# Moving the gate phase's token-side Strassen-Winograd sums from VectorE to GpSimd, interleaved with the spills of V

A Trainium2 kernel in raw Bass, reviewed for correctness before it was run.

## The reference

~~~python
import jax, jax.numpy as jnp
from jax import lax
import numpy as np
D_MODEL = 1024
BATCH = 1
SEQ = 1024
DEPTH = 2
N_A = DEPTH // 2
N_B = DEPTH - N_A
RET_HEADS = 4
RET_QK_DIM = D_MODEL // RET_HEADS
RET_V_DIM = 2 * D_MODEL // RET_HEADS
RET_CHUNK = 128
ROPE_BASE = 10000.0
RET_IN_WIDTH = 2 * RET_HEADS * RET_QK_DIM + 2 * RET_HEADS * RET_V_DIM
FOX_HEADS = 16
FOX_HEAD_DIM = D_MODEL // FOX_HEADS
Q_BLOCK = 128
FORGET_BIAS_CENTER = 2.0
D_FF = 4 * D_MODEL
EPS = 1e-6
MAX_POS_OFFSET = 4096
kernel_name = "yoco_retention_forgetting_attention_adaln"
def rms_norm(x, gain):
    xf = x.astype(jnp.float32)
    y = xf * lax.rsqrt(jnp.mean(xf * xf, axis=-1, keepdims=True) + EPS)
    return (y * gain.astype(jnp.float32)).astype(x.dtype)
def ada_modulate(x, gain, shift, scale):
    return rms_norm(x, gain) * (1 + scale[:, None, :]) + shift[:, None, :]
def rotary(x, positions):
    half = x.shape[-1] // 2
    inv_freq = ROPE_BASE ** (-jnp.arange(half, dtype=jnp.float32) / half)
    ang = positions.astype(jnp.float32)[..., None] * inv_freq
    cos = jnp.cos(ang)[:, :, None, :]
    sin = jnp.sin(ang)[:, :, None, :]
    xf = x.astype(jnp.float32)
    x1, x2 = xf[..., :half], xf[..., half:]
    out = jnp.concatenate([x1 * cos - x2 * sin, x1 * sin + x2 * cos], axis=-1)
    return out.astype(x.dtype)
def retention(q, k, v, gammas):
    B, S, H, Dk = q.shape
    Dv = v.shape[-1]
    C = RET_CHUNK
    NC = S // C
    dt = q.dtype
    k = k * (Dk ** -0.5)
    qc = q.reshape(B, NC, C, H, Dk).transpose(1, 0, 3, 2, 4)
    kc = k.reshape(B, NC, C, H, Dk).transpose(1, 0, 3, 2, 4)
    vc = v.reshape(B, NC, C, H, Dv).transpose(1, 0, 3, 2, 4)
    log_g = jnp.log(gammas.astype(jnp.float32))
    idx = jnp.arange(C, dtype=jnp.float32)
    rel = idx[:, None] - idx[None, :]
    intra_decay = jnp.where(rel >= 0, jnp.exp(log_g[:, None, None] * jnp.maximum(rel, 0.0)), 0.0)
    q_decay = jnp.exp(log_g[:, None] * (idx + 1.0))
    k_decay = jnp.exp(log_g[:, None] * (C - 1.0 - idx))
    chunk_decay = jnp.exp(log_g * C)
    scores = jnp.einsum('nbhqd,nbhkd->nbhqk', qc, kc) * intra_decay
    intra = jnp.einsum('nbhqk,nbhkv->nbhqv', scores.astype(dt), vc).astype(jnp.float32)
    def step(state, inp):
        q_i, k_i, v_i = inp
        cross = jnp.einsum('bhqd,bhdv->bhqv', q_i.astype(jnp.float32), state) * q_decay[None, :, :, None]
        upd = jnp.einsum('bhkd,bhkv->bhdv', (k_i.astype(jnp.float32) * k_decay[None, :, :, None]),
                         v_i.astype(jnp.float32))
        return state * chunk_decay[None, :, None, None] + upd, cross
    state0 = jnp.zeros((B, H, Dk, Dv), jnp.float32)
    _, cross = lax.scan(step, state0, (qc, kc, vc))
    out = intra + cross
    return out.transpose(1, 0, 3, 2, 4).reshape(B, S, H, Dv).astype(dt)
def retention_mixer(h, positions, w_in, norm_gain, w_out, gammas):
    B, S, _ = h.shape
    proj = h @ w_in
    qk_w = RET_HEADS * RET_QK_DIM
    v_w = RET_HEADS * RET_V_DIM
    q, k, v, g = jnp.split(proj, [qk_w, 2 * qk_w, 2 * qk_w + v_w], axis=-1)
    q = rotary(q.reshape(B, S, RET_HEADS, RET_QK_DIM), positions)
    k = rotary(k.reshape(B, S, RET_HEADS, RET_QK_DIM), positions)
    v = v.reshape(B, S, RET_HEADS, RET_V_DIM)
    y = retention(q, k, v, gammas)
    y = rms_norm(y, norm_gain).reshape(B, S, v_w)
    return (jax.nn.silu(g) * y) @ w_out
def shared_kv(x, c_act, kv_norm_gain, kv_w_ada, kv_b_ada, kv_w, forget_bias, k_norm_gain):
    B, S, D = x.shape
    shift, scale = jnp.split(c_act @ kv_w_ada + kv_b_ada, 2, axis=-1)
    h = ada_modulate(x, kv_norm_gain, shift, scale)
    kvf = h @ kv_w
    k, v, f = jnp.split(kvf, [D, 2 * D], axis=-1)
    k = rms_norm(k.reshape(B, S, FOX_HEADS, FOX_HEAD_DIM), k_norm_gain)
    v = v.reshape(B, S, FOX_HEADS, FOX_HEAD_DIM)
    log_f = jax.nn.log_sigmoid(f.astype(jnp.float32) + forget_bias.astype(jnp.float32))
    f_cum = jnp.cumsum(log_f, axis=1)
    return k, v, f_cum
def forgetting_attention(q, k, v, f_cum):
    B, S, H, Dh = q.shape
    NB = S // Q_BLOCK
    scale = Dh ** -0.5
    k_pos = jnp.arange(S)
    fk = f_cum.transpose(0, 2, 1)
    qb = q.reshape(B, NB, Q_BLOCK, H, Dh).transpose(1, 0, 3, 2, 4)
    fq = fk.reshape(B, H, NB, Q_BLOCK).transpose(2, 0, 1, 3)
    def block(args):
        q_blk, fq_blk, blk = args
        logits = jnp.einsum('bhqd,bkhd->bhqk', q_blk, k).astype(jnp.float32) * scale
        logits = logits + fq_blk[..., None] - fk[:, :, None, :]
        q_pos = blk * Q_BLOCK + jnp.arange(Q_BLOCK)
        causal = k_pos[None, :] <= q_pos[:, None]
        logits = jnp.where(causal, logits, -jnp.inf)
        p = jax.nn.softmax(logits, axis=-1).astype(v.dtype)
        return jnp.einsum('bhqk,bkhd->bqhd', p, v)
    out = lax.map(block, (qb, fq, jnp.arange(NB)))
    return out.transpose(1, 0, 2, 3, 4).reshape(B, S, H, Dh)
def fox_mixer(h, k, v, f_cum, w_in, q_norm_gain, w_out):
    B, S, D = h.shape
    q, og = jnp.split(h @ w_in, 2, axis=-1)
    q = rms_norm(q.reshape(B, S, FOX_HEADS, FOX_HEAD_DIM), q_norm_gain)
    y = forgetting_attention(q, k, v, f_cum).reshape(B, S, D)
    return (jax.nn.sigmoid(og) * y) @ w_out
def sq_relu_mlp(h, w1, w2):
    return jnp.square(jax.nn.relu(h @ w1)) @ w2
def setup_inputs(seed: int = 0) -> dict:
    key = jax.random.key(seed)
    ks = jax.random.split(key, 24)
    f32 = jnp.float32
    D = D_MODEL
    def w(k, shape, fan_in, s=1.0):
        return jax.random.normal(k, shape, f32) * (s * fan_in ** -0.5)
    def gain(k, shape):
        return 1.0 + 0.02 * jax.random.normal(k, shape, f32)
    x = jax.random.normal(ks[0], (BATCH, SEQ, D), f32)
    c = jax.random.normal(ks[1], (BATCH, D), f32)
    offset = jax.random.randint(ks[2], (BATCH, 1), 0, MAX_POS_OFFSET, dtype=jnp.int32)
    positions = offset + jnp.arange(SEQ, dtype=jnp.int32)[None, :]
    return {
        "x": x,
        "c": c,
        "positions": positions,
        "norm_mix_gain": gain(ks[3], (DEPTH, D)),
        "norm_mlp_gain": gain(ks[4], (DEPTH, D)),
        "w_ada": w(ks[5], (DEPTH, D, 6 * D), D, 0.5),
        "b_ada": 0.02 * jax.random.normal(ks[6], (DEPTH, 6 * D), f32),
        "w_mlp_in": w(ks[7], (DEPTH, D, D_FF), D),
        "w_mlp_out": w(ks[8], (DEPTH, D_FF, D), D_FF),
        "ret_w_in": w(ks[9], (N_A, D, RET_IN_WIDTH), D),
        "ret_norm_gain": gain(ks[10], (N_A, RET_HEADS, RET_V_DIM)),
        "ret_w_out": w(ks[11], (N_A, RET_HEADS * RET_V_DIM, D), RET_HEADS * RET_V_DIM),
        "kv_norm_gain": gain(ks[12], (D,)),
        "kv_w_ada": w(ks[13], (D, 2 * D), D, 0.5),
        "kv_b_ada": 0.02 * jax.random.normal(ks[14], (2 * D,), f32),
        "kv_w": w(ks[15], (D, 2 * D + FOX_HEADS), D),
        "forget_bias": FORGET_BIAS_CENTER + 0.1 * jax.random.normal(ks[16], (FOX_HEADS,), f32),
        "k_norm_gain": gain(ks[17], (FOX_HEAD_DIM,)),
        "fox_w_in": w(ks[18], (N_B, D, 2 * D), D),
        "q_norm_gain": gain(ks[19], (N_B, FOX_HEAD_DIM)),
        "fox_w_out": w(ks[20], (N_B, D, D), D),
    }
def reference(x, c, positions, norm_mix_gain, norm_mlp_gain, w_ada, b_ada, w_mlp_in, w_mlp_out,
              ret_w_in, ret_norm_gain, ret_w_out, kv_norm_gain, kv_w_ada, kv_b_ada, kv_w,
              forget_bias, k_norm_gain, fox_w_in, q_norm_gain, fox_w_out):
    c_act = jax.nn.silu(c)
    gammas = 1.0 - jnp.power(2.0, -5.0 - jnp.arange(RET_HEADS, dtype=jnp.float32))
    k_sh = v_sh = f_sh = None
    for layer in range(DEPTH):
        if layer == N_A:
            k_sh, v_sh, f_sh = shared_kv(x, c_act, kv_norm_gain, kv_w_ada, kv_b_ada, kv_w,
                                         forget_bias, k_norm_gain)
        ada = c_act @ w_ada[layer] + b_ada[layer]
        sh1, sc1, g1, sh2, sc2, g2 = jnp.split(ada, 6, axis=-1)
        h = ada_modulate(x, norm_mix_gain[layer], sh1, sc1)
        if layer < N_A:
            mix = retention_mixer(h, positions, ret_w_in[layer], ret_norm_gain[layer],
                                  ret_w_out[layer], gammas)
        else:
            j = layer - N_A
            mix = fox_mixer(h, k_sh, v_sh, f_sh, fox_w_in[j], q_norm_gain[j], fox_w_out[j])
        x = x + g1[:, None, :] * mix
        h = ada_modulate(x, norm_mlp_gain[layer], sh2, sc2)
        x = x + g2[:, None, :] * sq_relu_mlp(h, w_mlp_in[layer], w_mlp_out[layer])
    return x
_drawn_inputs = setup_inputs
def setup_inputs(seed=0):
    import zlib
    import numpy as np
    out = dict(_drawn_inputs(seed))
    spreads = {}
    factors = {'norm_mix_gain': 7.494,
     'norm_mlp_gain': 4.746,
     'ret_norm_gain': 8.0,
     'kv_norm_gain': 31.413,
     'kv_b_ada': 8.0,
     'forget_bias': 8.0,
     'k_norm_gain': 32.922,
     'q_norm_gain': 32.906}
    for name, (base, spread) in spreads.items():
        noise = np.random.default_rng([zlib.crc32(name.encode()), seed]).standard_normal(out[name].shape)
        drawn = base * np.exp(spread * noise) if base else spread * noise
        out[name] = __import__('jax').numpy.asarray(drawn.astype(out[name].dtype))
    for name, factor in factors.items():
        out[name] = (out[name] * factor).astype(out[name].dtype)
    return out
~~~

## The kernel before

This version passed the check below.

Parts that the change does not touch are left out, as marked.

~~~python
from contextlib import ExitStack
import numpy as np
import concourse.bass as bass
from concourse import mybir
ALU = mybir.AluOpType
ACT = mybir.ActivationFunctionType
AX = mybir.AxisListType
F32 = mybir.dt.float32
F32R = mybir.dt.float32r
BF16 = mybir.dt.bfloat16
I32 = mybir.dt.int32
P = 128
D = 1024
S = 1024
KT = D // P
HALF = 512
RET_HEADS = 4
RET_DK = D // RET_HEADS
RET_DV = 2 * D // RET_HEADS
VT = RET_DV // P
FOX_HEADS = 16
FOX_DH = D // FOX_HEADS
EPS = 1e-6
MASK = -1e30
W_QK, W_V = 0, 8
W_RET = 16
W_MLP0 = 24
W_FK, W_FV = 28, 32
W_FQ, W_OG = 36, 40
W_FOX = 44
W_MLP1 = 48
A_QK, A_V, A_MLP0 = 8, 24, 56
A_FK, A_FF, A_FV, A_FQ, A_OG, A_MLP1, A_OUT = 60, 68, 69, 85, 93, 101, 105
D_RET, D_MLP0, D_FOX, D_MLP1, D_END = 0, 64, 80, 112, 128
RING_RET, RING_MLP, RING_FOX = (4, 6, 2, 5), (4, 5, 6, 7), (0, 1, 2, 3)
H_SHIFT = (0, 24, 96, 48, 72)
Z_RET, Z_MLP0, Z_FOX, Z_MLP1 = 0, 32, 36, 52
ZR_MLP1 = 36
E_QK, E_V, E_FK, E_FV, E_FQ, E_OG = 16, 80, 80, 112, 112, 144
T_V, T_G, T_FK, T_FV, T_FQ = 16, 144, 272, 272, 336
ADA0, ADA1, ADAKV = 0, 48, 96
ADA_GROUPS = ((2,), (3,), (4,), (5,), (6,), (7,), (8,), (9,), (10,), (11,), (12,), (13,))
class Tally:
    def __init__(self, sem):
        self.sem, self.n, self.run = sem, 0, 0
    def add(self, ins):
        ins.then_inc(self.sem, 1)
        self.n += 1
        return self.now()
# ... lines 50 to 58 left out
def build(nc, x, vec_a, vec_b, forget_bias, positions, w_ada, kv_w_ada, w_mlp_in, w_mlp_out, ret_w_in,
          ret_w_out, kv_w, fox_w_in, fox_w_out, ret_decay, out):
    with ExitStack() as ctx:
        def sem(name):
            return ctx.enter_context(nc.semaphore(name))
        def sb(name, shape, dt=F32):
            return ctx.enter_context(nc.sbuf_tensor(name, shape, dt))
        def region(nbytes, *layouts):
            base, sets = nc.sbuf_base, []
            for layout in layouts:
                with ExitStack() as scope:
                    sets.append([scope.enter_context(nc.sbuf_tensor(n, s, d)) for n, s, d in layout])
# ... lines 71 to 155 left out
        ps = ctx.enter_context(nc.psum_tensor("ps", [P, 4, 2, HALF], F32))
# ... lines 157 to 176 left out
        def scratch(name, shape):
            return nc.dram_tensor(name, shape, F32, kind="Internal").ap()
# ... lines 179 to 251 left out
        C = 2 * P
        KT_BANK = (7, 4, 5)
        fox_blocks = [(hf, b, max(P * b, HALF * hf), HALF * (hf + 1) - max(P * b, HALF * hf))
                      for hf, order in ((0, (0, 1, 2, 3)), (1, (0, 1, 7, 2, 6, 3, 5, 4))) for b in order]
        NF = len(fox_blocks)
# ... lines 257 to 296 left out
        T_SLOT = 4
        FIRST_ROOTS = 3
        LAST_OG_ORDER, LAST_OG_FREE = (1, 4, 7, 2, 0, 3, 5, 6), 4
        V_ORDER, FV_ORDER = (0, 1, 2, 3, 4, 5, 6, 7), (2, 3, 4, 5, 6, 7, 0, 1)
        SLABS = (8, 6)
        NS, NP = len(SLABS), 7 * len(SLABS)
        P_OF = [(b, i) for b in range(NS) for i in range(7)]
        ADDS = (((0, 0),), ((0, 0),), ((0, 1),), ((1, 1),), ((1, 0), (1, 1)), ((0, 1),), ((1, 0),))
        RING_X = 4
        FIRST_SRC = (1, 2, 4, 1, 2, 4)
# ... lines 307 to 320 left out
        NE = len(ring_of)
        SRC_LOADS = [sum(t == src for t, _, _ in src_of) for src in range(5)]
# ... lines 323 to 334 left out
        N_MID, N_ADD = n_mid, n_add
# ... lines 336 to 346 left out
        PROD_A = (A11, A12, A11, S1, A21, A12, A22)
        SUMS = ((S1, A21, A22, ALU.add), (A21, A11, A21, ALU.subtract), (A11, S1, A11, ALU.subtract),
                (A12, A12, A11, ALU.subtract))
        SUM_OF = {3: 0, 4: 1, 2: 2, 5: 3}
        ADA_WIDE = 64
# ... lines 352 to 357 left out
        NQ = 14
        PAIRS_BEFORE, T_SUMS = (0, 8, 22), (10, 13, 13)
# ... lines 360 to 365 left out
        def raw_loaded(ph, q):
            return 16 * ((PAIRS_BEFORE[ph] + q) // 2) + 16
        def quarter(hf, kh):
            return (slice(None), slice(4 * kh, 4 * kh + 4), half(hf))
        def raw_part(q, m, first, count):
# ... lines 371 to 406 left out
        NG = 8
        FIRST_HI = (("w", 0), ("t", 0), ("t", 1), ("w", 1), ("t", 2), ("w", 2), ("t", 3), ("w", 3))
        FIRST_LO = (("w", 0), ("t", 1), ("w", 1), ("t", 0), ("t", 2), ("w", 2), ("t", 3), ("w", 3))
        FIRST_GATE = (("t", 0), ("t", 2), ("t", 1), ("w", 0), ("w", 1), ("w", 2), ("t", 3), ("w", 3))
        def first_at(ph, what, order):
            return 4 * (PAIRS_BEFORE[ph] + ph) + (order if ph else FIRST_GATE).index(what) + 1
        def t_split(ph, i, order=FIRST_LO):
            return first_at(ph, ("t", i), order)
        def in_split(ph, q, b, order=FIRST_LO):
            return first_at(ph, ("w", b), order) if q == 0 else 4 * (PAIRS_BEFORE[ph] + ph + q) + b + 5
        def t_summed(ph, n):
            return 4 * PAIRS_BEFORE[ph] + sum(T_SUMS[:ph]) + n
        def in_summed(ph, q, n):
# ... lines 420 to 437 left out
        def _(sp):
# ... lines 439 to 498 left out
            for n in range(4):
                sp.dma_start(x_quarter(n // 2, n % 2), xT[quarter(n // 2, n % 2)]).then_inc(x_moved[n], 16)
            for i in range(3):
                for j in range(2):
# ... lines 503 to 525 left out
            for n in range(4):
                sp.dma_start(xT[quarter(n // 2, n % 2)], x_quarter(n // 2, n % 2)).then_inc(x_moved[n], 16)
            with sp.Fori(1, RET_HEADS) as h:
                for j in range(2):
                    load_pair(h * 2 + (W_RET + j), j, out_pair(ret_w_out, h * 512, j))
            def mlp_loads(base, layer, d_end):
                for j in range(2):
                    load_pair(base + j, j, in_pair(w_mlp_in[layer], 256 * j))
                def spill_x(hf, kh):
                    sp.wait_ge(d_free, d_end - 16 + 8 * hf + 4 * kh + 5)
                    sp.dma_start(x_quarter(hf, kh), xT[quarter(hf, kh)]).then_inc(x_moved[2 * hf + kh], 16)
                def load_in(q):
                    if q < 2:
# ... lines 539 to 543 left out
                def reload_x(hf, kh):
                    sp.dma_start(xT[quarter(hf, kh)], x_quarter(hf, kh)).then_inc(x_moved[2 * hf + kh], 16)
                spill_x(0, 0)
                spill_x(0, 1)
# ... lines 548 to 610 left out
                for j in range(2):
                    load_pair(g * 2 + (W_FOX + j), j, out_pair(fox_w_out, g * 512, j))
                for h in range(9) if g == 0 else range(9, FOX_HEADS):
                    if h == 0:
                        sp.wait_ge(h_part_free, 1)
                        for dst, src in head_parts(1)[:4]:
                            sp.dma_start(dst, src).then_inc(second_qk_loaded, 16)
                    save_max(h)
            mlp_loads(W_MLP1, 1, D_MLP1)
            for t in range(8):
                if t in (5, 7):
                    sp.wait_ge(out_copied, t // 2 - 1)
                else:
                    sp.wait_ge(a_free, A_OUT + (t if t < 5 else 5) + 1)
                sp.dma_start(out[t * P:(t + 1) * P, :], out_stage[:, t, :]).then_inc(out_done, 16)
            sp.wait_ge(out_done, 16 * 8)
        @block.gpsimd
        def _(pool):
            for t in range(3):
                pool.dma_start(xin[t], x[t * P:(t + 1) * P, :]).then_inc(stage_dma[t], 16)
            nc.gpsimd.memset(ident[:], 0.0).then_inc(const_ready, 1)
            nc.gpsimd.memset(ident_b[:], 0.0).then_inc(const_ready, 1)
            nc.gpsimd.memset(mask_b[:], 0.0).then_inc(const_ready, 1)
            pool.wait_ge(const_ready, 3)
            for m in (ident, ident_b):
                if m is ident_b:
                    for t in range(3, 8):
                        pool.dma_start(xin[t], x[t * P:(t + 1) * P, :]).then_inc(stage_dma[t], 16)
                    pool.dma_start(misc[:, 4, :].bitcast(I32), positions.partition_broadcast(P)).then_inc(pos_loaded, 16)
                nc.gpsimd.affine_select(out=m[:], in_=m[:], compare_op=ALU.not_equal, fill=1.0, base=0,
                                        pattern=[[-1, P]], channel_multiplier=1).then_inc(const_ready, 1)
            nc.gpsimd.affine_select(out=mask_b[:], in_=mask_b[:], compare_op=ALU.is_ge, fill=MASK, base=0,
                                    pattern=[[-1, P]], channel_multiplier=1).then_inc(const_ready, 1)
            def wait_run(waited, value):
                pool.wait_ge(const_ready, 6)
                pool.wait_ge(waited, value)
            def spill(slot, dst, waited, value):
                wait_run(waited, value)
                pool.dma_start(dst, stage[:, slot, :]).then_inc(stage_dma[slot], 16)
            def spill_v(dst, unit, a_base, order):
                for n in range(4):
                    slot = T_SLOT + n % 2
                    wait_run(a_free, unit * 8 + (a_base + 2 * n + 2))
                    rows = dst[order[2 * n] * P:(order[2 * n] + 2) * P, bass.ds(unit * HALF, HALF)]
                    pool.dma_start(rows.rearrange("(b p) n -> p b n", p=P),
                                   stage[:, slot, :].rearrange("p (b n) -> p b n", n=HALF))\
                        .then_inc(stage_dma[slot], 16)
            def sum_squares(a):
                for hf in range(2):
                    squares_before, sums_before = 16 * a - 8 + 8 * hf, 13 * (a - 1) + 7 * hf
                    for k in range(1, 8 - hf):
                        pool.wait_ge(sq_ready, squares_before + k + 1)
                        if k > 1:
                            pool.wait_ge(sq_used, sums_before + k - 1)
                        before = squared[:, 0, half(hf)] if k == 1 else rstd[:, half(hf)]
                        nc.gpsimd.tensor_tensor(rstd[:, half(hf)], before, squared[:, k % 2, half(hf)], ALU.add)\
                            .then_inc(sq_used, 1)
            with pool.Fori(0, 4) as i:
                for j in range(4):
                    spill(j, qk_s[bass.ds(i * 4 + j, 1)].rearrange("a p n -> p (a n)"),
                          rot_done, i * 2 + (j // 2 + 1))
            with pool.Fori(0, 4) as i:
                spill_v(v_s, i, A_V, V_ORDER)
            pool.wait_ge(rot_done, 8)
            def load_decay(h, in_tile, q_tile, done):
                dec = ret_decay[bass.ds(h, 1)]
                for dst, src in ((in_tile[:, 0:P], dec[:, :, 0:P].rearrange("a p n -> p (a n)")),
                                 (in_tile[:, P:388], dec[:, :, 0:260].rearrange("a p n -> p (a n)")),
                                 (q_tile, dec[:, 0:1, 0:260].rearrange("a b n -> (a b n)").partition_broadcast(P))):
                    pool.dma_start(dst, src).then_inc(done, 16)
            load_decay(0, rdec_first, qdec_first, ret_first_loaded)
            def spill_gates(q):
                for u in range(2):
                    spill(T_SLOT + u, g_s[2 * q + u], g_done, 2 * q + u + 1)
            for q in range(NG - 1):
                spill_gates(q)
            for j in range(4):
                pool.wait_ge(stage_dma[j], E_FK)
            for j in range(2):
                pool.wait_ge(stage_dma[T_SLOT + j], T_G)
            for dst, src, n in ((rk_first[:], qk_s[8:10, :, 0:HALF].rearrange("a p n -> p a n"), 3),
                                (rq_first[:], qk_s[0:2, :, 0:HALF].rearrange("a p n -> p a n"), 3),
                                (rv_first[:], v_s[0:HALF, 0:RET_DV].rearrange("(b p) n -> p b n", p=P), 4)):
                pool.wait_ge(in_full, full(0, NG - 1, n))
                pool.dma_start(dst, src).then_inc(ret_first_loaded, 16)
            spill_gates(NG - 1)
            pool.wait_ge(in_full, full(0, NG, 0))
            def load_head(h):
                def tokens(src, first, hf):
                    return src[bass.ds(first, 2), :, hf * HALF:(hf + 1) * HALF].rearrange("a p n -> p a n")
                for hf in range(2):
                    cols = slice(hf * HALF, (hf + 1) * HALF)
                    pool.dma_start(rq[:, :, cols], tokens(qk_s, h * 2, hf)).then_inc(ret_loaded[hf], 16)
                    pool.dma_start(rk[:, :, cols], tokens(qk_s, h * 2 + 8, hf)).then_inc(ret_loaded[hf], 16)
                    if hf == 0:
                        load_decay(h, rdec, qdec[:], ret_loaded[0])
                    rows = v_s[cols, bass.ds(h * RET_DV, RET_DV)].rearrange("(b p) n -> p b n", p=P)
                    pool.dma_start(rv[:, 4 * hf:4 * hf + 4, :], rows).then_inc(ret_loaded[hf], 16)
            def load_gate(h):
                pool.dma_start(rg[:], g_s[bass.ds(h * VT, VT)].rearrange("a p n -> p a n"))\
                    .then_inc(ret_g_loaded, 16)
            upper = slice(HALF, S)
# ... lines 713 to 724 left out
            def mlp(layer):
# ... lines 726 to 734 left out
                def spill_t(i):
                    pool.wait_ge(const_ready, 6)
                    pool.wait_ge(t_done, i * 4 + (layer * 56 + 4))
                    pool.dma_start(t_s[:, bass.ds(i, 1)].rearrange("t a p n -> p t (a n)"), t_stage[:, 0:7, :])\
# ... lines 739 to 777 left out
            spill_heads(fq_hi_s, fq_lo_s, 8)
            def load_qk(h, done, first=0):
                for dst, src in head_parts(h)[first:]:
                    pool.dma_start(dst, src).then_inc(done, 16)
            def load_v(h):
                at = h % 2 * 64
                rows = fv_s.rearrange("(b p) n -> p b n", p=P)[:, :, h * 64:h * 64 + 64]
                dst, done = (fv_first, first_v_loaded) if h == 0 else (fv[:, h % 2], fox_v_loaded[h % 2])
                pool.dma_start(dst[:, :, at:at + 64], rows).then_inc(done, 16)
            def load_og(pr):
                pool.dma_start(fog[:], og_s[pr]).then_inc(og_loaded, 16)
# ... lines 789 to 825 left out
        def _(act):
# ... lines 827 to 867 left out
            def evac(job, j, par, slot_free, func=ACT.Copy):
                act.wait_ge(a_full, job + (j + 1))
                act.wait_ge(stage_dma[j], slot_free)
                nc.scalar.activation(stage[:, j, :], pair[par], func).then_inc(a_free, 1)
            def in_trip(i, w_base, a_base, slot_base, per_body, func):
                for j in range(4):
                    if j % 2 == 0:
                        prep(i * 2 + (w_base + j // 2 + 1), (j // 2 + 1) % 2)
                    evac(i * 4 + a_base, j, (a_base + j) % 2, i * per_body + slot_base, func)
            def in_phase(trips, w_base, a_base, slot_base, per_body, func=ACT.Copy):
                with act.Fori(0, trips) as i:
                    in_trip(i, w_base, a_base, slot_base, per_body, func)
# ... lines 880 to 903 left out
            for j in range(4):
# ... lines 905 to 907 left out
                act.wait_ge(a_full, 2 * j + 2)
                nc.scalar.activation(xT[:, :, token_tile(2 * j + 1)], turned(2 * j + 1), ACT.Copy).then_inc(a_free, 2)
            prep(0, 0, first=True)
            for k in range(4):
# ... lines 912 to 923 left out
            with act.Fori(1, 4) as i:
                in_trip(i, W_QK, A_QK, E_QK, 16, ACT.Copy)
            def v_trip(i, w_base, a_base, t_base, stage_free, order, after=None, before=None):
                prep(i * 2 + (w_base + 1), 1)
                if before:
# ... lines 929 to 932 left out
                for n, t in enumerate(order):
                    slot = T_SLOT + n // 2 % 2
                    act.wait_ge(a_full, i * 8 + (a_base + n + 1))
                    act.wait_ge(stage_dma[slot], i * 32 + (t_base + 16 * (n // 4)))
                    nc.scalar.activation(stage[:, slot, half(n % 2)], bank[t], ACT.Copy).then_inc(a_free, 1)
                    if after:
                        after(n)
            def gate_t_high(i):
                raw, hi, _ = gate_t_tiles(i)
                act.wait_ge(in_sum_done, t_summed(0, (3, 10, 6, 10)[i]))
                if i == 0:
                    for j in range(4):
# ... lines 945 to 950 left out
            def gate_high(q, b):
# ... lines 952 to 960 left out
                else:
                    act.wait_ge(in_sum_done, in_summed(0, q, (3, 4)[b - 1]))
                nc.scalar.activation(hi, raw, ACT.Copy).then_inc(split_hi_done, 1)
            def before_gates():
# ... lines 965 to 1071 left out
            next_input(1, 1, D_MLP0, W_MLP0)
            def mlp(layer, w_base, a_base, ready_base, z_base):
                def relu(j):
                    act.wait_ge(a_full, a_base + j + 1)
                    act.wait_ge(z_ready, ready_base + j - 1)
                    nc.scalar.activation(relu_out[:, j % 2, :], pair[(a_base + j) % 2], ACT.Relu).then_inc(a_free, 1)
                def t_high(i):
                    raw, hi, _ = t_tiles(i)
                    act.wait_ge(in_sum_done, t_summed(layer + 1, (1, 9, 5, 13)[i]))
                    if i == 2:
                        act.wait_ge(split_lo_done, t_split(layer + 1, 0))
                    if i == 3:
                        act.wait_ge(a_full, a_base + 4)
                    nc.scalar.activation(hi, raw, ACT.Copy).then_inc(split_hi_done, 1)
                def in_high(q, b):
# ... lines 1087 to 1093 left out
                    else:
                        act.wait_ge(in_sum_done, in_summed(layer + 1, q, (3, 4)[b - 1]))
                    nc.scalar.activation(hi, raw, ACT.Copy).then_inc(split_hi_done, 1)
                def keep(q, n):
# ... lines 1098 to 1181 left out
            next_input(2, 2, D_FOX, W_FK)
            def head_norm_phase(trips, w_base, a_base, slot_base, u_base, between=None, begun=False):
                def evac_head(i, j):
                    evac(i * 4 + a_base, j, (a_base + j) % 2, i * 16 + slot_base)
                def head_squares(i, j):
                    act.wait_ge(a_free, i * 4 + (a_base + j + 1))
                    act.wait_ge(hn_done, i * 4 + (u_base + j + 1))
                    nc.scalar.activation(stage[:, T_SLOT + j % 2, :], stage[:, j, :], ACT.Square)\
# ... lines 1190 to 1299 left out
        def _(dve):
            step = Tally(dve_step)
            TT, TS, STT = nc.vector.tensor_tensor, nc.vector.tensor_scalar, nc.vector.scalar_tensor_tensor
            def chain(ins):
                step.add(ins)
                dve.wait_ge(dve_step, step.now())
# ... lines 1306 to 1309 left out
            def ada_tile(chunk, k):
# ... lines 1311 to 1316 left out
                else:
                    dve.wait_ge(ada_acc_done, n)
                    ins = STT(out=ada_acc, in0=raw, scalar=c_act[:, k:k + 1], in1=ada_acc,
                              op0=ALU.mult, op1=ALU.add)
                ins.then_inc(ada_acc_done, 1)
                if k == KT - 1:
                    ada_turn(chunk)
# ... lines 1324 to 1331 left out
            def ada_lane_columns(g, src=ada_ps):
                dve.wait_ge(ada_ps_done, g + 1)
                cols = slice(ADA_GROUPS[g][0] * 8, ADA_GROUPS[g][-1] * 8 + 8)
                for a in range(4):
                    rows = slice(32 * a, 32 * a + 32)
                    ins = TT(ada[rows, cols], src[rows, a:32 * len(ADA_GROUPS[g]):4], bias_a[rows, cols], ALU.add)
                ins.then_inc(ada_read, 1)
            def modulation(b, scale_at, gain_at):
                STT(out=mod[:, b, :], in0=ada[:, scale_at:scale_at + KT], scalar=1.0,
                    in1=vec[:, gain_at:gain_at + KT], op0=ALU.add, op1=ALU.mult).then_inc(mod_done, 1)
                dve.wait_ge(mod_done, b + 4)
            def scaled(b, pos):
                hf, k = h_item(b, pos)
                if b in (1, 4) and k % 4 == 0:
                    dve.wait_ge(x_moved[2 * hf + k // 4], 32 * (b // 4) + 48)
                STT(out=h_temp(b, pos), in0=xT[:, k, half(hf)], scalar=mod[:, b, k:k + 1], in1=rstd[:, half(hf)],
                    op0=ALU.mult, op1=ALU.mult).then_inc(xn_ready, 1)
            def h_low(b, pos):
                hf, k = h_item(b, pos)
                dve.wait_ge(h_hi_done, 16 * b + pos + 1)
                STT(out=h_lo[:, k, half(hf)], in0=h_temp(b, pos), scalar=ada[:, H_SHIFT[b] + k:H_SHIFT[b] + k + 1],
                    in1=h_hi[:, k, half(hf)].bitcast(F32), op0=ALU.add, op1=ALU.subtract).then_inc(h_lo_done, 1)
            def normed(b, first, last):
                for pos in range(first, last):
# ... lines 1356 to 1366 left out
            nc.vector.tensor_copy(mean_head[:], plain).then_inc(mean_ready, 1)
            dve.wait_ge(const_ready, 4)
            diagonal = lane_sum[:, 0:32]
            chain(TT(diagonal, ident[:, 0:32], ident[:, 32:64], ALU.add))
# ... lines 1371 to 1378 left out
            def x_evac(j):
                dve.wait_ge(a_full, 2 * j + 1)
                nc.vector.tensor_copy(xT[:, :, token_tile(2 * j)], turned(2 * j)).then_inc(x_evacuated, 1)
            def x_norm(j):
                dve.wait_ge(stat_full, j + 1)
# ... lines 1384 to 1389 left out
            def part(g, x):
# ... lines 1391 to 1394 left out
                for k in range(4 * x, 4 * x + 4):
# ... lines 1396 to 1404 left out
                    else:
                        ins.then_inc(part_done, 1)
            def first_columns(g):
                def both(t):
# ... lines 1409 to 1413 left out
                else:
                    ins.then_inc(ada_read, 2)
                    dve.wait_ge(ada_read, 2)
                at = ADA0 + KT + 2 * g
                STT(out=mod[:, 0, 2 * g:2 * g + 2], in0=ada[:, at:at + 2], scalar=1.0,
                    in1=vec[:, MIX0_G + 2 * g:MIX0_G + 2 * g + 2], op0=ALU.add, op1=ALU.mult).then_inc(mod_done, 1)
            def first_low(k):
                dve.wait_ge(h_hi_done, 2 * k + 2)
                dve.wait_ge(h_made, k + 1)
                TT(h_lo[:, k, :], xr[:, k, :], h_hi[:, k, :].bitcast(F32), ALU.subtract).then_inc(h_lo_done, 2)
            x_evac(0)
            x_evac(1)
# ... lines 1426 to 1445 left out
            TWO_PI = 2 * np.pi
# ... lines 1447 to 1449 left out
            MAGIC, PI = 1.5 * 2 ** 23, 3.1415925
# ... lines 1451 to 1462 left out
            dve.wait_ge(c_trig_done, 3)
            def rotary(unit, j):
                dve.wait_ge(a_free, unit + (A_QK + j + 2))
                if unit + j:
                    dve.wait_ge(rot_done, (unit + j) // 2)
                x1, x2 = stage[:, j, :], stage[:, j + 1, :]
                t1, t2 = stage[:, T_SLOT, :], stage[:, T_SLOT + 1, :]
                step.add(TT(t1, x1, sinT[:], ALU.mult))
                chain(TT(t2, x2, sinT[:], ALU.mult))
                step.add(TT(x1, x1, cosT[:], ALU.mult))
                chain(TT(x2, x2, cosT[:], ALU.mult))
                step.add(TT(x1, x1, t2, ALU.subtract))
                TT(x2, x2, t1, ALU.add).then_inc(rot_done, 1)
            def first_trip():
                prep(W_QK + 2, 0)
                rotary(0, 0)
                ada_tiles(2, 0, 3)
                rotary(0, 2)
            def second_trip():
                prep(W_QK + 3, 1)
                ada_tiles(2, 3, 8)
                rotary(4, 0)
                prep(W_QK + 4, 0)
                ada_tiles(3, 0, 4)
                ada_lane_columns(0)
                ada_tiles(3, 4, 8)
                rotary(4, 2)
            def qk_trip(i, before=None):
                for j in range(4):
                    if j % 2 == 0:
                        prep(i * 2 + (W_QK + j // 2 + 1), (j // 2 + 1) % 2)
                    if before and j == 1:
                        before()
                    ada_tiles(i + 2, *((0, 3), (3, 6), (6, 8), (8, 8))[j])
                    if j == 3:
                        ada_lane_columns(i)
                    if j % 2:
                        rotary(i * 4, j - 1)
            first_trip()
            second_trip()
            qk_trip(2, before=lambda: ada_lane_columns(1))
            qk_trip(3)
            def gate_t_sums(i):
                out = xT[(quarter(0, 0), quarter(1, 1), quarter(1, 0), quarter(0, 1))[i]]
                plus = ((1, 0), (1, 1), (1, 1), (0, 1))[i]
                minus = (quarter(0, 0), quarter(0, 0), quarter(1, 0), quarter(1, 1))[i]
                at = quarter(*plus)
                done = t_summed(0, (0, 6, 3, 8)[i])
                if i in (1, 3):
                    dve.wait_ge(in_sum_done, done)
                first = xT[minus] if i in (1, 3) else h_hi[minus].bitcast(F32)
                TT(out, h_hi[at].bitcast(F32), first, ALU.subtract).then_inc(in_sum_done, 1)
                dve.wait_ge(in_sum_done, done + 1)
                TT(out, out, h_lo[at].bitcast(F32), ALU.add).then_inc(in_sum_done, 1)
                if i in (0, 2):
                    dve.wait_ge(in_sum_done, done + 2)
                    TT(out, out, h_lo[minus].bitcast(F32), ALU.subtract).then_inc(in_sum_done, 1)
            def gate_t_low(i):
                raw, hi, lo = gate_t_tiles(i)
                dve.wait_ge(split_hi_done, t_split(0, i))
                TT(lo, raw, hi.bitcast(F32), ALU.subtract).then_inc(split_lo_done, 1)
            def gate_sums(q):
                a11, a12, a21, a22 = (raw_part(q, m, k, 4) for m in range(2) for k in (0, 4))
                s2, s1, s3, s4 = (gate_sum_rows(r, 1)[:, 0, :].rearrange("p (k n) -> p k n", n=P) for r in range(4))
                if q:
                    dve.wait_ge(split_lo_done, in_split(0, q - 1, 2))
                dve.wait_ge(in_loaded[q % 2], raw_loaded(0, q))
                TT(s1, a21, a22, ALU.add).then_inc(in_sum_done, 1)
                TT(s3, a11, a21, ALU.subtract).then_inc(in_sum_done, 1)
                dve.wait_ge(in_sum_done, in_summed(0, q, 1))
                TT(s2, s1, a11, ALU.subtract).then_inc(in_sum_done, 1)
                dve.wait_ge(in_sum_done, in_summed(0, q, 3))
                TT(s4, a12, s2, ALU.subtract).then_inc(in_sum_done, 1)
            def gate_low(q, b):
                raw, hi, lo = in_batch(q, b, gate_sum_rows)
                dve.wait_ge(split_hi_done, in_split(0, q, b))
                TT(lo, raw, hi.bitcast(F32), ALU.subtract).then_inc(split_lo_done, 1)
            def gate_add(q, n):
                at, row, kept, i = ((0, 3, 2, 5), (1, 0, 0, 2), (2, 1, 1, 6))[n]
                dve.wait_ge(in_full, full(0, q, i))
                dve.wait_ge(p_copied, copied(0, q, kept + 1))
                if n < 2:
                    dve.wait_ge(stage_dma[T_SLOT + 1 - n], T_G + 16 * q)
                TT(g_tiles[:, row, :], gate_banks(q)[at], g_kept[kept], ALU.add).then_inc(c_added, 1)
            def v_trip(i):
                prep(i * 2 + (W_V + 1), 1)
                ada_tiles(i + 6, 0, 8)
                if i < 3:
                    prep(i * 2 + (W_V + 2), 0)
            v_trip(0)
            for n in range(4):
                dve.wait_ge(x_moved[n], 16)
            gate_t_sums(0)
            ada_lane_columns(4, ada_ps_v)
            v_trip(1)
            gate_t_sums(2)
            ada_lane_columns(5, ada_ps_v)
            v_trip(2)
            gate_t_sums(1)
            gate_t_sums(3)
            ada_lane_columns(6, ada_ps_v)
            gate_t_low(0)
            v_trip(3)
            gate_sums(0)
            gate_t_low(2)
            gate_t_low(1)
            gate_low(0, 0)
            gate_low(0, 1)
            ada_lane_columns(7, ada_ps_v)
            gate_low(0, 2)
            gate_t_low(3)
            gate_low(0, 3)
            for q in range(NG):
                chunk = 10 + q // 2
                if q:
                    gate_low(q, 3)
                if q + 1 < NG:
                    gate_sums(q + 1)
                    gate_low(q + 1, 0)
                if q and q % 2 == 0:
                    ada_lane_columns(chunk - 3, ada_ps_g)
                for k in range(4 * (q % 2), 4 * (q % 2) + 2):
                    ada_tile(chunk, k)
                if q + 1 < NG:
                    gate_low(q + 1, 1)
                for n in range(3):
                    gate_add(q, n)
                if q + 1 < NG:
                    gate_low(q + 1, 2)
                for k in range(4 * (q % 2) + 2, 4 * (q % 2) + 4):
                    ada_tile(chunk, k)
            prep(W_RET, 0)
            ada_lane_columns(11, ada_ps_g)
            def add_job(d_job, q, gate, ring):
                dve.wait_ge(d_full, d_job + (q + 1))
                x_half = xT[:, q % 8, half(q // 8)]
                STT(out=x_half, in0=bank[ring[q % 4]], scalar=ada[:, gate + q % 8:gate + q % 8 + 1],
                    in1=x_half, op0=ALU.mult, op1=ALU.add).then_inc(d_free, 1)
            def next_input(a, b, first, d_end, gate, ring, next_pair, scale_at, gain_at):
# ... lines 1602 to 1635 left out
            def ret_head(h, add, first=False):
# ... lines 1637 to 1707 left out
                if first:
                    for n in range(4):
                        dve.wait_ge(x_moved[n], 32)
                add(0)
                add(1)
# ... lines 1713 to 1732 left out
            next_input(1, 1, 5, D_MLP0, ADA0 + 16, RING_RET, W_MLP0, ADA0 + 32, MLP_G)
            def mlp(layer, w_base, a_base, z_base, ready_base, gate):
                def square(s, j, out):
                    dve.wait_ge(a_free, s * 4 + (a_base + j + 1))
                    src = relu_out[:, j % 2, :]
                    if len(out.shape) == 3:
# ... lines 1739 to 1751 left out
                def token_sums(i):
                    b = (1, 4)[layer]
                    at = H_SHIFT[b]
                    if i == 0:
                        step.add(TT(shift_diff[:], ada[:, at + 4:at + 8], ada[:, at:at + 4], ALU.subtract))
                        dve.wait_ge(xn_ready, 16 * b + 16)
                        TT(xT[quarter(0, 0)], xT[quarter(1, 0)], xT[quarter(0, 0)], ALU.subtract).then_inc(in_sum_done, 1)
                        dve.wait_ge(dve_step, step.now())
                    for k in range(4) if i else ():
                        if i == 2:
                            t3 = xT[:, k, half(1)]
                            dve.wait_ge(in_sum_done, t_summed(layer + 1, 1))
                            ins = STT(out=t3, in0=xT[:, 4 + k, half(1)], scalar=shift_diff[:, k:k + 1], in1=t3,
                                      op0=ALU.add, op1=ALU.subtract)
                        elif i == 1:
                            t2 = xT[:, 4 + k, half(1)]
                            dve.wait_ge(in_sum_done, t_summed(layer + 1, 2 + k))
                            ins = STT(out=t2, in0=t2, scalar=ada[:, at + 4 + k:at + 5 + k], in1=xT[:, k, half(0)],
                                      op0=ALU.add, op1=ALU.subtract)
                        else:
                            t4 = xT[:, 4 + k, half(0)]
                            dve.wait_ge(in_sum_done, t_summed(layer + 1, 6 + k))
                            ins = STT(out=t4, in0=t4, scalar=ada[:, at + 4 + k:at + 5 + k], in1=xT[:, 4 + k, half(1)],
                                      op0=ALU.add, op1=ALU.subtract)
                        ins.then_inc(in_sum_done, 1)
                def t_low(i):
                    raw, hi, lo = t_tiles(i)
                    dve.wait_ge(split_hi_done, t_split(layer + 1, i, FIRST_HI))
                    TT(lo, raw, hi.bitcast(F32), ALU.subtract).then_inc(split_lo_done, 1)
                def in_sums(q):
# ... lines 1782 to 1784 left out
                    dve.wait_ge(in_loaded[q % 2], raw_loaded(layer + 1, q))
                    TT(s1, a21, a22, ALU.add).then_inc(in_sum_done, 1)
                    TT(s3, a11, a21, ALU.subtract).then_inc(in_sum_done, 1)
                    dve.wait_ge(in_sum_done, in_summed(layer + 1, q, 1))
                    TT(s2, s1, a11, ALU.subtract).then_inc(in_sum_done, 1)
                    dve.wait_ge(in_sum_done, in_summed(layer + 1, q, 3))
                    TT(s4, a12, s2, ALU.subtract).then_inc(in_sum_done, 1)
                def in_low(q, b):
                    raw, hi, lo = in_batch(q, b)
# ... lines 1794 to 1813 left out
                def finish(q):
# ... lines 1815 to 1818 left out
                    if sums:
                        dve.wait_ge(c_squared, done + 2)
                        block_sums(q + 2, (0, 1, 2))
                    dve.wait_ge(p_copied, copied(layer + 1, q, 4))
                    relu_square(t_stage[:, 1, :], t_stage[:, 1, :])
                    if sums:
                        dve.wait_ge(c_squared, done + 3)
                        block_sums(q + 2, (3,))
                def low(e):
# ... lines 1828 to 1847 left out
                def add_product(n):
                    at = (n + 1) % 2 * 4
                    for mh, th in ADDS[n] if n < 7 else ():
                        dve.wait_ge(x_moved[2 * th + mh], layer * 32 + 64)
                    for m in range(4):
                        dve.wait_ge(o_full, layer * 4 * NP + 4 * n + m + 1)
# ... lines 1854 to 1931 left out
            next_input(2, 2, 0, D_FOX, ADA0 + 40, RING_MLP, W_FK, ADAKV + 8, KV_G)
            def head_norms(trips, w_base, a_base, u_base, gain_at, tiles_free, between=None, begun=False):
                def apply(u, j):
                    dve.wait_ge(hrstd_done, u + (j + 1))
# ... lines 1936 to 2091 left out
        def _(pe):
            MM = nc.tensor.matmul
# ... lines 2094 to 2652 left out
def kernel(x, c, positions, norm_mix_gain, norm_mlp_gain, w_ada, b_ada, w_mlp_in, w_mlp_out, ret_w_in,
# ... lines 2654 to 2679 left out
    args = [nc.dram_tensor(k, v.shape, mybir.dt.from_np(v.dtype), kind="ExternalInput").ap()
            for k, v in arrays.items()]
    res = nc.dram_tensor("out", (S, D), F32, kind="ExternalOutput").ap()
# ... lines 2683 to 2686 left out
~~~

## The change

The ten subtractions and additions that build the four token-side sums for the gate product leave the VectorE queue, which is busy splitting weights and accumulating the AdaLN projection. GpSimd now does them during the V projection, one operation after each of the first ten V spills. The `pool.Fori` loop around `spill_v` is unrolled in Python so that each spill can carry a different operation. Consumers still find progress in `in_sum_done`, with the same counts as before.

~~~diff
--- before.py
+++ after.py
@@ -1,5 +1,6 @@
 from contextlib import ExitStack
+import itertools
 import numpy as np
 import concourse.bass as bass
 from concourse import mybir
 ALU = mybir.AluOpType
@@ -646,16 +647,18 @@
                 pool.wait_ge(waited, value)
             def spill(slot, dst, waited, value):
                 wait_run(waited, value)
                 pool.dma_start(dst, stage[:, slot, :]).then_inc(stage_dma[slot], 16)
-            def spill_v(dst, unit, a_base, order):
+            def spill_v(dst, unit, a_base, order, between=None):
                 for n in range(4):
                     slot = T_SLOT + n % 2
                     wait_run(a_free, unit * 8 + (a_base + 2 * n + 2))
                     rows = dst[order[2 * n] * P:(order[2 * n] + 2) * P, bass.ds(unit * HALF, HALF)]
                     pool.dma_start(rows.rearrange("(b p) n -> p b n", p=P),
                                    stage[:, slot, :].rearrange("p (b n) -> p b n", n=HALF))\
                         .then_inc(stage_dma[slot], 16)
+                    if between:
+                        between()
             def sum_squares(a):
                 for hf in range(2):
                     squares_before, sums_before = 16 * a - 8 + 8 * hf, 13 * (a - 1) + 7 * hf
                     for k in range(1, 8 - hf):
@@ -668,10 +671,31 @@
             with pool.Fori(0, 4) as i:
                 for j in range(4):
                     spill(j, qk_s[bass.ds(i * 4 + j, 1)].rearrange("a p n -> p (a n)"),
                           rot_done, i * 2 + (j // 2 + 1))
-            with pool.Fori(0, 4) as i:
-                spill_v(v_s, i, A_V, V_ORDER)
+            T_OPS = [(i, n) for i in (0, 2, 1, 3) for n in range(2 if i in (1, 3) else 3)]
+            def gate_t_sum(i, n):
+                out = xT[(quarter(0, 0), quarter(1, 1), quarter(1, 0), quarter(0, 1))[i]]
+                plus = quarter(*((1, 0), (1, 1), (1, 1), (0, 1))[i])
+                minus = (quarter(0, 0), quarter(0, 0), quarter(1, 0), quarter(1, 1))[i]
+                done = t_summed(0, (0, 6, 3, 8)[i])
+                pool.wait_ge(const_ready, 6)
+                if n or i in (1, 3):
+                    pool.wait_ge(in_sum_done, done + n)
+                if n == 0:
+                    pool.wait_ge(h_lo_done, 16)
+                    first = xT[minus] if i in (1, 3) else h_hi[minus].bitcast(F32)
+                    ins = nc.gpsimd.tensor_tensor(out, h_hi[plus].bitcast(F32), first, ALU.subtract)
+                elif n == 1:
+                    ins = nc.gpsimd.tensor_tensor(out, out, h_lo[plus].bitcast(F32), ALU.add)
+                else:
+                    ins = nc.gpsimd.tensor_tensor(out, out, h_lo[minus].bitcast(F32), ALU.subtract)
+                ins.then_inc(in_sum_done, 1)
+            for n in range(4):
+                pool.wait_ge(x_moved[n], 16)
+            ops = iter(T_OPS)
+            for i in range(4):
+                spill_v(v_s, i, A_V, V_ORDER, lambda: [gate_t_sum(*op) for op in itertools.islice(ops, 1)])
             pool.wait_ge(rot_done, 8)
             def load_decay(h, in_tile, q_tile, done):
                 dec = ret_decay[bass.ds(h, 1)]
                 for dst, src in ((in_tile[:, 0:P], dec[:, :, 0:P].rearrange("a p n -> p (a n)")),
@@ -1501,23 +1525,8 @@
             first_trip()
             second_trip()
             qk_trip(2, before=lambda: ada_lane_columns(1))
             qk_trip(3)
-            def gate_t_sums(i):
-                out = xT[(quarter(0, 0), quarter(1, 1), quarter(1, 0), quarter(0, 1))[i]]
-                plus = ((1, 0), (1, 1), (1, 1), (0, 1))[i]
-                minus = (quarter(0, 0), quarter(0, 0), quarter(1, 0), quarter(1, 1))[i]
-                at = quarter(*plus)
-                done = t_summed(0, (0, 6, 3, 8)[i])
-                if i in (1, 3):
-                    dve.wait_ge(in_sum_done, done)
-                first = xT[minus] if i in (1, 3) else h_hi[minus].bitcast(F32)
-                TT(out, h_hi[at].bitcast(F32), first, ALU.subtract).then_inc(in_sum_done, 1)
-                dve.wait_ge(in_sum_done, done + 1)
-                TT(out, out, h_lo[at].bitcast(F32), ALU.add).then_inc(in_sum_done, 1)
-                if i in (0, 2):
-                    dve.wait_ge(in_sum_done, done + 2)
-                    TT(out, out, h_lo[minus].bitcast(F32), ALU.subtract).then_inc(in_sum_done, 1)
             def gate_t_low(i):
                 raw, hi, lo = gate_t_tiles(i)
                 dve.wait_ge(split_hi_done, t_split(0, i))
                 TT(lo, raw, hi.bitcast(F32), ALU.subtract).then_inc(split_lo_done, 1)
@@ -1549,18 +1558,12 @@
                 ada_tiles(i + 6, 0, 8)
                 if i < 3:
                     prep(i * 2 + (W_V + 2), 0)
             v_trip(0)
-            for n in range(4):
-                dve.wait_ge(x_moved[n], 16)
-            gate_t_sums(0)
             ada_lane_columns(4, ada_ps_v)
             v_trip(1)
-            gate_t_sums(2)
             ada_lane_columns(5, ada_ps_v)
             v_trip(2)
-            gate_t_sums(1)
-            gate_t_sums(3)
             ada_lane_columns(6, ada_ps_v)
             gate_t_low(0)
             v_trip(3)
             gate_sums(0)
~~~

## The check

The check is the build for the chip, then a run in the instruction-level simulator with its race detector on. The run must end, and the outputs must be finite and agree with the reference within bounds. The ways it can end:

A. it passes
B. a data race: two accesses to the same memory (SBUF, PSUM or DRAM) that nothing orders, a PSUM bank conflict among them
C. a semaphore race: a wait that different increments can meet, or an increment or clear that is not ordered with a wait and can change what the wait sees
D. deadlock or hang: instructions wait on each other for ever, whether the build finds the cycle, the simulator stops, or the run times out
E. NaN or inf turns up in an output or on the way
F. wrong values: finite, but they differ from the reference by more than the check allows
G. a read of memory that was never written or still holds another tile's data, or an access out of bounds
H. the build refuses the kernel: no space, an operand or instruction that the hardware rules do not allow, or a check of the builder such as low-precision accumulation
I. the chip stops the program with an error

## The review, before the run

**Data dependences of the moved operations: safe.**
- `pool.wait_ge(x_moved[n], 16)` for all four quarters orders the spill of `xT` before it is overwritten.
- `pool.wait_ge(h_lo_done, 16)` covers `h_lo`: `first_low` adds 2 for each of eight k. It covers `h_hi` too, because VectorE waited on `h_hi_done` before each of those writes.
- The order is (0,0..2), (2,0..2), (1,0..1), (3,0..1), with bases 0, 3, 6, 8. Each `done + n` equals the number of operations before it.
- Every read of an earlier result has a wait: ≥6 for i=1, ≥8 for i=3, and `done + n` for the in-place steps. The Trainium skill's "GPSIMD Engine Reference" says consecutive Pool instructions are no barrier between cores; these waits supply one.

**Operands and Python: safe.** The operands are fp32 SBUF views and none is in PSUM. `islice(ops, 1)` issues ten operations over sixteen spills. `bass.ds` with a plain integer is already used by `load_decay(0, ...)`.

**Deadlock: unlikely.**
- The last operation follows spill (2,1), which needs `a_free` ≥ A_V + 20, four evacuations into V trip 2.
- ScalarE's `gate_t_high(1)` and `(3)` wait for 10. This hangs only if one of them stands before that evacuation; the code shown gives no sign of it.
- The `x_moved` wait now stands before the first V spill. ScalarE can evacuate four tiles of trip 0 without that spill. SP appears to issue the x spill before the later V loads.

**Reads by gate_t_low: probably safe.** VectorE's `gate_t_low(i)` reads what GpSimd wrote, ordered through `in_sum_done`, ScalarE and `split_hi_done`. If `lo` overwrites `raw` in `xT`, `gate_t_low(0)` must also follow operation (1,0), which reads `xT` quarter (0,0). `gate_t_high(0)` waits only for 3, so that order would rest on the stage-slot chain. It holds once ScalarE is past the fifth evacuation of trip 2.

**Increments of `in_sum_done`: the least trustworthy place.** Before, every increment came from VectorE, so program order fixed the count. Now GpSimd makes increments 1 to 10 and VectorE makes the rest.

The first VectorE increment is in `gate_sums(0)`. For q=0 the only wait there is `dve.wait_ge(in_loaded[q % 2], raw_loaded(0, q))`, followed at once by `TT(s1, a21, a22, ALU.add).then_inc(in_sum_done, 1)` and another increment for `s3`. Nothing waits for `t_summed(0, 10)` first.

Indirect order falls short as well:
- `gate_t_low(0)` proves count 3 by `gate_t_high(0)`'s own wait.
- `v_trip(3)` runs `prep` of pair 15. Its ScalarE half follows the trip 2 evacuations.
- Those evacuations need `stage_dma` from spills (2,0) and (2,1).
- Spill (2,1) is issued after operation 9, which is (3,0), but without waiting for it to complete.
- Operation 10, which is (3,1), is issued after spill (2,1). Only its own `in_sum_done` increment announces its completion.
- Among the waits shown before `gate_sums(0)`, none requires that increment. `gate_t_low(1)`, which would carry it from ScalarE's wait, comes after `gate_sums(0)`.

So nine GpSimd increments plus one from VectorE can give 10. ScalarE's wait `t_summed(0, (3, 10, 6, 10)[i])` for i=1 could then pass before quarter (0,1) is finished. GpSimd's own wait ≥9 is exposed in the same way.

In time, GpSimd should be well ahead, so the values would probably be right. A detector that follows ordering rather than timing should still object. A VectorE wait for count 10 before `gate_sums(0)`, or a separate semaphore for GpSimd, would close it. One escape remains: ScalarE lines left out could run `gate_t_high(1)` before it prepares pair 15.

**Numerics: unchanged.** These are the same fp32 operations in the same order per element.

Chances: A 20%, B 9%, C 60%, D 6%, E 1%, F 2%, G 1%, H 1%, I 0%.

Forecast: C.

## The result

The version failed with a semaphore race.

~~~text
SemaphoreRace: DVE (I-5769) increments semaphore 249:in_sum_done from 10 to 11 and is not ordered after Pool (I-811)'s wait for it >= 9, which can be met by Pool (I-805) (incremented it to 9) and also by this update: on hardware the wait may pass after either.
~~~

## The repair

A later version passed the same check. Against the failing version:

~~~diff
--- before.py
+++ after.py
@@ -1529,18 +1529,20 @@
             def gate_t_low(i):
                 raw, hi, lo = gate_t_tiles(i)
                 dve.wait_ge(split_hi_done, t_split(0, i))
                 TT(lo, raw, hi.bitcast(F32), ALU.subtract).then_inc(split_lo_done, 1)
             def gate_sums(q):
                 a11, a12, a21, a22 = (raw_part(q, m, k, 4) for m in range(2) for k in (0, 4))
                 s2, s1, s3, s4 = (gate_sum_rows(r, 1)[:, 0, :].rearrange("p (k n) -> p k n", n=P) for r in range(4))
                 if q:
                     dve.wait_ge(split_lo_done, in_split(0, q - 1, 2))
+                else:
+                    dve.wait_ge(in_sum_done, t_summed(0, 10))
                 dve.wait_ge(in_loaded[q % 2], raw_loaded(0, q))
                 TT(s1, a21, a22, ALU.add).then_inc(in_sum_done, 1)
                 TT(s3, a11, a21, ALU.subtract).then_inc(in_sum_done, 1)
                 dve.wait_ge(in_sum_done, in_summed(0, q, 1))
                 TT(s2, s1, a11, ALU.subtract).then_inc(in_sum_done, 1)
                 dve.wait_ge(in_sum_done, in_summed(0, q, 3))
                 TT(s4, a12, s2, ALU.subtract).then_inc(in_sum_done, 1)
             def gate_low(q, b):
                 raw, hi, lo = in_batch(q, b, gate_sum_rows)
~~~

## Why

The change splits one counter between two engines. Before it, every visible increment of `in_sum_done` in the gate phase came from VectorE, so the order of one queue gave each count a single meaning. After it, GpSimd makes increments 1 to 10 in `gate_t_sum`, and VectorE continues in `gate_sums(0)`.

The update in the message raises the count from 10 to 11, so it is the eleventh. Among the lines shown, that is `TT(s1, a21, a22, ALU.add).then_inc(in_sum_done, 1)` at q=0.

`T_OPS` counts out as (0,0), (0,1), (0,2), (2,0), (2,1), (2,2), (1,0), (1,1), (3,0), (3,1). For i=3 the base is `t_summed(0, 8)`, which is 8. Operation (3,0) is therefore the ninth and raises the count to 9, which fits Pool I-805. Operation (3,1) waits for `done + n` = 9, which fits Pool I-811.

In the failing version, `gate_sums(0)` waits before its first increment only with `dve.wait_ge(in_loaded[q % 2], raw_loaded(0, q))`. Two histories can therefore bring the counter to 9:
- nine GpSimd increments, as in the run;
- eight GpSimd increments and one from VectorE, so that the wait passes before (3,0) has completed.

The reported wait is 9, not 8, and the stage slots offer a likely reason. Operation (3,0) follows spill (2,0), and (3,1) follows spill (2,1). Trip 2's last ScalarE evacuations wait for spill (2,1), so VectorE may inherit the order up to the issue of that spill through `prep`. The wait for 8 stands before that point and the wait for 9 after it. The body of `prep` is left out, so this link is not shown.

In the run all ten GpSimd increments had landed before VectorE's. The checker objected to missing order, not to a wrong value.

The repair adds `else: dve.wait_ge(in_sum_done, t_summed(0, 10))`. With `PAIRS_BEFORE[0]` = 0 and an empty sum, the value is 10. VectorE cannot make its first increment until GpSimd has made all ten, and the tenth comes after GpSimd's wait for 9 in GpSimd's own queue. Any count up to 10 can then come from GpSimd alone.

The same line covers ScalarE's waits for 10 in `gate_t_high(1)` and `gate_t_high(3)`. It cures the ambiguity rather than hiding it, and the repaired version passed. Only q=0 needs it, since later q follow in VectorE's queue.

The unrolling of the `spill_v` loop and the waits on `x_moved` and `h_lo_done` do not cause the fault. The placement of the `between` callback bears on which waits the slot chain reaches, but the repair leaves all of these alone.

The evidence does not settle whether ScalarE's waits for 10 would have been reported next, or what the new wait costs in time.

## On a chip

The tool says that on hardware the wait may pass after either increment, but in its run GpSimd's ten came first, so harm needs GpSimd to fall behind. For the reported wait, (3,1) reads the same partitions that (3,0) writes, and the Trainium skill's "GPSIMD Engine Reference" warns only of partitions written by a different core, so damage there is not established. By the code shown, ScalarE's wait for 10 in `gate_t_high(1)` could pass at least one operation early; no run shows this.

## The review in hindsight

The forecast was right. The deciding step was to ask who makes each increment before and after the move: "Now GpSimd makes increments 1 to 10 and VectorE makes the rest." The review then followed the indirect order through `prep` and the stage slots, and found that it ends at the issue of spill (2,1), before (3,1) begins. The reported wait for 9 stands just past that point.

The review put ScalarE's wait for 10 in front, with "nine GpSimd increments plus one from VectorE can give 10". The tool named GpSimd's own wait, which the review gave one sentence: "GpSimd's own wait ≥9 is exposed in the same way." Its arithmetic, eight from GpSimd plus one from VectorE, was not worked out. Cause, culprit update and proposed cure all match the result; the first cure it offered is the repair's line.

Its guess that "GpSimd should be well ahead" agrees with the message, where the update goes from 10 to 11.

## What to carry to other kernels

When work moves to another engine but keeps its semaphore, list who makes each increment. If a second engine now continues the count, check that its first increment is ordered after the first engine's last one; otherwise consider separate semaphores.
Equal totals do not show safety: for every wait on the counter, ask whether an increment from the other engine could stand in for the one that is meant.
An indirect chain reaches only up to the instruction it ends at: whatever the engine issues after it is not ordered by that chain, and where it ends at the issue of a DMA, as with spill (2,1), compute that the engine issued before may still be unfinished.
